# A change to a kernel

A Trainium2 kernel in raw Bass. Each change is traced through the code before it is run; then its result is given, and at the end why.

## The inputs

From the reference program:

~~~python
D_MODEL = 1024
BATCH = 1
SEQ = 512
DEPTH = 1
N_HEADS_A = 8
HEAD_DIM_A = 64
N_IDX_HEADS = 16
IDX_DIM = 64
TOPK_MAX = 256
N_HEADS_B = 8
QK_NOPE_DIM = 64
QK_ROPE_DIM = 32
V_DIM_B = 64
Q_LORA = 384
KV_LORA = 256
D_MIX = N_HEADS_A * HEAD_DIM_A + N_HEADS_B * V_DIM_B
D_FF = 2816
ROPE_THETA = 10000.0
EPS = 1e-6
Q_BLOCK = 128
PROJ_SIZES = (
    N_HEADS_A * HEAD_DIM_A,
    HEAD_DIM_A,
    HEAD_DIM_A,
    N_IDX_HEADS * IDX_DIM,
    IDX_DIM,
    N_IDX_HEADS,
    Q_LORA,
    KV_LORA,
    QK_ROPE_DIM,
)
D_PROJ = sum(PROJ_SIZES)
CTX_LEN = 256
GRID_W = 64
D_CONV = 1024
CONV_W = 3
N_Q_HEADS = 8
N_KV_HEADS = 2
HEAD_DIM = 128
GROUP = N_Q_HEADS // N_KV_HEADS
N_MOD = 9
Q_W = N_Q_HEADS * HEAD_DIM
KV_W = N_KV_HEADS * HEAD_DIM
PIECE_WIDTHS = (D_CONV, D_CONV, D_CONV, Q_W, KV_W, KV_W, 2 * D_MODEL)
D_IN = int(sum(PIECE_WIDTHS))
SPLITS = tuple(int(s) for s in np.cumsum(PIECE_WIDTHS)[:-1])
_drawn_inputs = setup_inputs
def setup_inputs(seed=0):
    out = dict(first_inputs(seed))
    for name, value in second_inputs(seed + 1).items():
        if name != "x":
            out[name + "_2"] = value
    return out
def setup_inputs(seed=0):
    import zlib
    import numpy as np
    out = dict(_drawn_inputs(seed))
    spreads = {}
    factors = {'g_q_lat': 5.279,
     'g_kv_lat': 3.717,
     'ctx_2': 8.0,
     'c_ctx_2': 3.475,
     'b_mod_2': 2.702,
     'norm1_g_2': 3.57,
     'norm3_g_2': 3.589,
     'q_norm_g_2': 8.0,
     'k_norm_g_2': 8.0}
    for name, (base, spread) in spreads.items():
        noise = np.random.default_rng([zlib.crc32(name.encode()), seed]).standard_normal(out[name].shape)
        drawn = base * np.exp(spread * noise) if base else spread * noise
        out[name] = __import__('jax').numpy.asarray(drawn.astype(out[name].dtype))
    for name, factor in factors.items():
        out[name] = (out[name] * factor).astype(out[name].dtype)
    return out
~~~

## The kernel

This version passes the check below. Parts that the changes do not touch are left out, as marked.

~~~python
import concourse.bass as bass
from concourse import mybir
from contextlib import ExitStack
P = 128
F32 = mybir.dt.float32
F32R = mybir.dt.float32r
ACT = mybir.ActivationFunctionType
ALU = mybir.AluOpType
AX = mybir.AxisListType
ds = bass.ds
T, TC, D, DFF = 512, 256, 1024, 2816
KD = D // P
# ... lines 13 to 18 left out
NT = T // P
HA, HB = 8, 8
HC, KVC, TK = 8, 2, T + TC
IDX_HEADS, TOPK = 16, 128
# ... lines 23 to 46 left out
def build(nc, inp, out):
    ctx = ExitStack()
    with ctx:
# ... lines 50 to 57 left out
        NH = sb("NH", [P, KD, T + TC], F32R)
# ... lines 59 to 61 left out
        NL = sb("NL", [P, KD, T + TC], F32R)
# ... lines 63 to 67 left out
        eps, warm = sb("eps", [P, 1]), sb("warm", [P, 1])
        Z, FOLD = sb("Z", [P, ZCOLS]), sb("FOLD", [P, P])
        SA = sb("SA", [P, 2, T + TC])
        VA = sb("VA", [P, 2, T + TC])
# ... lines 72 to 103 left out
        BIAS = sb("BIAS", [P, NT - 1, T], F32, a1)
        CM = sb("CM", [P, T], F32, a1)
# ... lines 106 to 108 left out
        WI = sb("WI", [P, NT, IDX_HEADS], F32, a1)
        early = ExitStack()
        QIH = sb("QIH", [P, 8, T - P], F32R, early)
        KIH, KIL = sb("KIH", [P, T], F32R, early), sb("KIL", [P, T], F32R, early)
        CQ = sb("CQ", [P, 5, T], F32, early)
# ... lines 114 to 117 left out
        VB = sb("VB", [P, NT, HB, P], F32, a1)
# ... lines 119 to 136 left out
        PS = ctx.enter_context(nc.psum_tensor("PS", [P, 8 * 512], F32))
        B = [PS[:, i * 512:(i + 1) * 512] for i in range(8)]
        G, U, CG, CU = (B[0], B[2]), (B[1], B[3]), (B[4], B[6]), (B[5], B[7])
# ... lines 140 to 142 left out
        psum_free = sem("psum_free")
# ... lines 144 to 159 left out
        rope_y, rope_mm, rope_out = sem("rope_y"), sem("rope_mm"), sem("rope_out")
        lat_out = sem("lat_out")
        a_loaded = sem("a_loaded")
        ix_mm, ix_relu, ix_acc = sem("ix_mm"), sem("ix_relu"), sem("ix_acc")
        ix_hi, ix_split = sem("ix_hi"), sem("ix_split")
# ... lines 165 to 180 left out
        act_s, dve_s, pool_s, c2_s = sem("act_s"), sem("dve_s"), sem("pool_s"), sem("c2_s")
        out_s = sem("out_s")
        f_q, f_sq, f_acc, f_mm, f_rms, f_r = (sem(f"f_{c}") for c in ("q", "sq", "acc", "mm", "rms", "r"))
# ... lines 184 to 198 left out
        v_b, pj_b = plan(1), plan(2, 3)
# ... lines 200 to 244 left out
        def wait(eng, s, value):
            if value is not None:
                eng.wait_ge(s, value)
        VF, SF = VA[:, :, :].rearrange("p a t -> p (a t)"), SA[:, :, :].rearrange("p a t -> p (a t)")
        norms = []
        class Norm:
            def __init__(self, src, n, tok, gain, dst=None, shift=None, ready=None, early=False, rows=False):
                self.src, self.n, self.tok, self.gain, self.dst, self.shift = src, n, tok, gain, dst, shift
                self.ready = ready
                self.base, self.no = sum(m.n for m in norms if m.applied), sum(not m.rows for m in norms)
                self.rows, self.sq = rows, sum(m.n for m in norms if not m.rows)
# ... lines 256 to 258 left out
                self.lo, self.lo2 = sum(m.n - len(m.pooled) for m in norms if m.dst), sum(len(m.pooled) for m in norms)
                self.mm, self.acc = sum(m.sums for m in norms), sum(m.n - 2 for m in norms if m.early)
                self.low = sum(m.n for m in norms if m.dst)
                self.cols = tok // P
                self.dg = sum(m.cols for m in norms)
# ... lines 264 to 269 left out
        def scaled(m, k):
            return VF[:, (k % 3) * T:(k % 3 + 1) * T] if m.tok == T else VA[:, k % 2, T:T + TC]
        def low_ready(m, k):
            if k in m.pooled:
                return norm_lo2, m.lo2 + len([x for x in m.pooled if x <= k])
            return norm_lo, m.lo + len([x for x in range(k + 1) if x not in m.pooled])
        def norm_bank(m):
            return B[6] if m is norm_c1 else B[5] if m in (norm_c2, norm_kv, norm_x1) else B[7]
        def squares(m, k):
# ... lines 279 to 285 stand in the diff
        def x_src(k):
            return X[:, k, :]
        def n_dst(k):
            return NH[:, k, 0:T], NL[:, k, 0:T]
        def items_of(n):
            found = []
            for half, t in enumerate(W_IN_TILES[2 * n:2 * n + 2]):
                name, j = t[0], t[1]
                found += {"qi": [("rope", half, VA[:, half, 0:T])] if name == "qi" else None,
# ... lines 295 to 297 left out
            return found
        ITEMS = [items_of(n) for n in range(10)]
        ITEM0 = [sum(len(x) for x in ITEMS[:n]) for n in range(11)]
        COPIED = [[h for h, t in enumerate(W_IN_TILES[2 * n:2 * n + 2]) if t[0] != "lat"] for n in range(10)]
        COPY0 = [sum(len(x) for x in COPIED[:n]) for n in range(11)]
        UNITS = [("b", h, q) for h in range(HB) for q in range(NT)] + [("a", h, q) for q in range(NT) for h in range(HA)]
        PER_GROUP = 8
        NG = len(UNITS) // PER_GROUP
        def q_scores(u):
            kind, h, q = UNITS[u]
            keys = (q + 1) * P
            if kind == "b":
                return QB[0:96, h % 4, q * P:(q + 1) * P], KB[0:96, h % 4, 0:keys], keys
            r = slice((h % 2) * 64, (h % 2) * 64 + 64)
            return QA[r, h // 2, q * P:(q + 1) * P], KA[r, 0:keys], keys
        def pt_of(u):
            kind, h, q = UNITS[u]
            if kind == "b":
                return PT[:, :].rearrange("p (h s q) -> p h s q", h=2, s=NT)[:, h % 2, 0:q + 1, q * P:(q + 1) * P]
            return PT[:, :].rearrange("p (s h q) -> p s h q", s=NT, h=8)[:, 0:q + 1, (h % 2) * 4 + h // 2, :]
        def heads_out(g, n):
# ... lines 319 to 332 stand in the diff
            return (VF[:, (u % 4) * T:(u % 4 + 1) * T] if u % 4 < 3 else SF[:, 2 * T:3 * T])
        def p_slot2(u):
            return (VA, SA)[u % 4 // 2][:, u % 2, :]
        def stat(t, u):
            return t[:, u % 4:u % 4 + 1]
# ... lines 338 to 342 left out
        def pairs_ready(b0):
            return lambda k: ((half_x, TAILS.index(b0 + KD // 2 - 1) + 1) if k == KD - 2
                              else (psum_free, b0 + k // 2 + 1))
        def stream_ready(stages):
            return pairs_ready(stages[-1][1])
        norm_mix = Norm(x_src, KD, T, lambda k: vec("g_mix", k), n_dst, ready=stream_ready(ffn1), early=True)
        norm_q = Norm(lambda k: CQ[:, k, :], 3, T, lambda k: vec("g_q_lat", k), n_dst,
                      ready=lambda k: (lat_out, k + 1))
        norm_kv = Norm(lambda k: CQ[:, 3 + k, :], 2, T, lambda k: vec("g_kv_lat", k), lambda k: n_dst((3, 7)[k]),
                       ready=lambda k: (lat_out, k + 4))
        norm2 = Norm(x_src, KD, T, lambda k: vec("g_ffn2", k), n_dst,
                     ready=pairs_ready(wo_b), early=True)
# ... lines 355 to 360 left out
        def modulated(which, src, tok, dst, ready, early=False, rows=False):
            i, v = MODULATED[which][1] - 1, MODULATED[which][2]
            g = GX if which == 0 else GS[:, which, :]
            return Norm(src, KD, tok, lambda k: g[:, k:k + 1], dst,
                        shift=lambda k: MOD[:, i * KD + k, v:v + 1], ready=ready, early=early, rows=rows)
# ... lines 366 to 370 left out
        norm_out = Norm(x_src, KD, T, lambda k: vec("final", k), None, ready=stream_ready(ffn4), early=True)
        KR = PT2[:, :, :, :].rearrange("p s e q -> p (s e q)")
        KXB = [(G, U)[h][k_b % 2] for h in range(KVC)]
        KCB = [B[5][:, h * TC:(h + 1) * TC] for h in range(KVC)]
        def q_bank(i):
            return (G, U)[i % 2][(q_b + i // 2) % 2]
# ... lines 377 to 383 left out
        def _(sp):
# ... lines 385 to 405 left out
            def gate_up(b0, n, wg, cg, wu, cu, m0=None):
                for b, j, s, _ in stage(sp, b0, n):
                    wait(sp, w_lo, after(b, -1))
# ... lines 409 to 413 left out
            def pairs(b0, n, w, k0, kn, c0, straight=False, m0=None):
                for b, j, s, _ in stage(sp, b0, n, straight):
                    wait(sp, w_lo, after(b, -1))
# ... lines 417 to 433 left out
            for n in range(10):
# ... lines 435 to 442 left out
                if n == 1:
# ... lines 444 to 448 left out
                    sp.dma_start(CM[:, :], inp["causal"]).then_inc(a_loaded, 16)
            s = v_b % 2
            sp.wait_ge(w_lo, v_b - 1)
# ... lines 452 to 491 left out
        def _(pe):
# ... lines 493 to 514 left out
            def norm(m, banks_free):
                norm_sums(m, banks_free)
                norm_spread(m, banks_free)
            def norm_sums(m, banks_free):
                if m is norm_x2:
                    pe.wait_ge(psum_free, banks_free)
                sums = (0, m.n - 1) if m.early else range(m.n)
                for i, k in enumerate(sums):
                    if m.early and k == 0:
                        pe.wait_ge(norm_acc, m.acc + m.n - 2)
                    else:
                        pe.wait_ge(norm_sq, m.sq + k + 1)
                    for t in range(m.cols):
                        last = pe.matmul(norm_bank(m)[:, t:t + 1], squares(m, k)[:, t * P:(t + 1) * P], ones[:, 0:1],
                                         start=i == 0 and t == 0, stop=k == m.n - 1, skip_group_check=True)
                    last.then_inc(norm_mm, 1)
            def norm_spread(m, banks_free):
                wait(pe, psum_free, banks_free)
                warm_up = m.dst and m.tok == T and m.n == KD
                if warm_up:
                    busy(4)
                pe.wait_ge(norm_dg, m.dg + m.cols)
                for t in range(m.cols):
                    pe.matmul(norm_bank(m)[:, t * P:(t + 1) * P], spread(roots(m), t), ident[:, :], start=True, stop=True)\
                        .then_inc(norm_bc, 1)
                if warm_up and m is not norm_x1:
                    busy(5)
            def busy(n):
                for _ in range(n):
                    pe.matmul(B[6][:, 0:P], ident[:, :], ones[:, :], start=True, stop=True)
            def begin(b):
                if isinstance(b, int) and b == 0:
                    pe.wait_ge(first_lo, 1)
# ... lines 548 to 555 stand in the diff
                        pe.wait_ge(norm_hi, m.low + k + 1)
                        pe.matmul(o, wh, xh(k), start=k == 0, stop=False)
                        pe.matmul(o, wl, xh(k), start=False, stop=False)
                        pe.wait_ge(*low_ready(m, k))
                        last = pe.matmul(o, wh, xl(k), start=False, stop=k == kn - 1)
                        continue
                    if ready is not None:
                        pe.wait_ge(ready[0], ready[1] + k + 1)
                    for o, (xh, xl) in zip(outs, xs):
                        pe.matmul(o, wh, xh(k), start=k == 0, stop=False)
                        pe.matmul(o, wh, xl(k), start=False, stop=False)
                    for o, (xh, xl) in zip(outs, xs):
                        last = pe.matmul(o, wl, xh(k), start=False, stop=k == kn - 1)
                return last
            def tiles(outs, wt, xs, kn, ready=None, m=None, within=None, halves=None):
                ks = list(range(kn))
                if halves is not None:
                    ks = ks[halves[0]:] + ks[:halves[0]]
                for i, k in enumerate(ks):
                    if halves is not None and i == KD // 2:
                        pe.wait_ge(*halves[1])
                    if within and k == kn - 2:
# ... lines 578 to 580 left out
                    elif ready is not None:
                        pe.wait_ge(ready[0], ready[1] + k + 1)
                    w = [wt(half, k) for half in range(2)]
                    for x, (xh, xl) in enumerate(xs):
                        for half in range(2):
                            pe.matmul(outs[half][x], w[half][0], xh(k), start=i == 0, stop=False)
                        for half in range(2):
                            pe.matmul(outs[half][x], w[half][1], xh(k), start=False, stop=False)
                    if m is not None:
                        pe.wait_ge(*low_ready(m, k))
                    for x, (xh, xl) in enumerate(xs):
                        for half in range(2):
                            last = pe.matmul(outs[half][x], w[half][0], xl(k), start=False, stop=i == kn - 1)
# ... lines 594 to 599 left out
            def gate_up(b0, n, xs, banks, ready, xu=None, ready_u=None, m=None):
                for b, j, s, _ in stage(pe, b0, n, m is norm_x1):
                    begin(b)
                    def wt(half, k):
                        c = (half * KD + k) * P
                        return WH[s][:, c:c + P], WL[s][:, c:c + P]
# ... lines 606 to 644 left out
            def pairs(b0, n, xs, banks, kn, ready=None, straight=False, also=None, halves=None):
                for b, j, s, _ in stage(pe, b0, n, straight):
                    begin(b)
                    def wt(half, k):
                        c = (k * 2 + half) * P
                        return WH[s][:, c:c + P], WL[s][:, c:c + P]
                    if isinstance(b, int) and b in TAILS:
                        tile(banks[0][s], lambda k: wt(0, k), xs, kn, ready).then_inc(half_mm, 1)
# ... lines 653 to 666 left out
            xcb = [[[G[s][:, :], CG[s][:, 0:TC]] for s in range(2)], [[U[s][:, :], CU[s][:, 0:TC]] for s in range(2)]]
            XS = [part(NH, NL, 0, T)]
            XCS = XS + [part(NH, NL, T, T + TC)]
            HS = [part(HH, HL, 0, T)]
            HCS = HS + [part(HH, HL, T, T + TC)]
            def ffn(stages, m, h0, xs, hs, banks, last=False):
                for c, (kn, (bg, bd)) in enumerate(zip(CHUNKS, stages)):
                    gate_up(bg, kn, xs, banks, None, m=m if c == 0 else None)
                    ctx = m is norm2 and c == 0
                    pairs(bd, KD // 2, hs, banks, kn, (h_split, h0), c == 2 or ctx, ctx_work if ctx else None)
                    h0 += kn
# ... lines 678 to 685 left out
            ffn(ffn1, norm1, H0["ffn1"], XS, HS, xb)
            norm(norm_mix, w_in_b)
            def items(n):
                for i, (kind, half, _) in enumerate(ITEMS[n], ITEM0[n]):
                    y = COPY0[n] + COPIED[n].index(half)
                    src = SA[:, y % 2, 0:T]
                    pe.wait_ge(rope_y, y + 1)
                    if i >= 2:
                        pe.wait_ge(rope_out, i - 1)
# ... lines 695 to 704 left out
            def values(t):
                s = v_b % 2
                if t == 0:
                    begin(v_b)
                    pe.wait_ge(norm_lo, norm_kv.lo + 2)
                if t >= 2:
                    pe.wait_ge(v_out, t - 1)
                for k in range(2):
                    xh, xl = (z[:, (3, 7)[k], t * P:(t + 1) * P] for z in (NH, NL))
                    wh, wl = (z[s][:, k * 512:(k + 1) * 512] for z in (WH, WL))
                    pe.matmul(B[4 + 2 * (t % 2)][:, :], xh, wh, start=k == 0, stop=False)
# ... lines 716 to 758 stand in the diff
                b = pj_b + n
                s = b % 2
                begin(b)
                def q_product(i):
                    if i >= 2:
# ... lines 764 to 771 left out
                for i in range(4):
# ... lines 773 to 789 left out
                    pe.matmul(B[4][0:96, :], PERM[0:96, 1, 1, 0:96], SF[0:96, (i % 2) * T:(i % 2 + 1) * T],
# ... lines 791 to 793 left out
            def scores(u):
                if u >= 2:
                    pe.wait_ge(at_m, u - 1)
                q, k, keys = q_scores(u)
                pe.matmul(B[u % 2][:, 0:keys], q, k, start=True, stop=True).then_inc(at_s, 1)
# ... lines 799 to 891 left out
            for n in range(HC // 2 + 1):
# ... lines 893 to 895 left out
                for half in range(2):
                    def wt(k):
                        c = (k * 2 + half) * P
                        return WH[s][:, c:c + P], WL[s][:, c:c + P]
# ... lines 900 to 912 left out
            for t in range(TK // P):
                if t == 2:
                    head_sums(HC // 2 - 1)
                    head_swaps(HC // 2 - 1)
                    pe.wait_ge(psum_free, v2_b)
# ... lines 918 to 976 left out
        def _(act):
            def split(s, at, b):
                act.wait_ge(w_loaded[1 - s], at)
                wait(act, pe_done, after(b, 0))
                act.activation(WH[1 - s][:, :], RAW[1 - s][:, :], ACT.Copy).then_inc(w_hi, 1)
# ... lines 982 to 986 left out
            def norm_squares(m, k0=0, k1=None):
                for k in range(k0, k1 or m.n):
                    act.wait_ge(*m.ready(k))
                    if m.early and k >= 3:
                        act.wait_ge(norm_acc, m.acc + k - 2)
                    if not m.early and m.n == KD and k >= 2:
                        act.wait_ge(norm_mm, m.mm + k - 1)
                    if m is norm_x1:
                        act.activation(squares(m, k), m.src(k), ACT.Square, scale=QF[:, k:k + 1]).then_inc(norm_sq, 1)
                        if k >= 3:
                            act.wait_ge(f_acc, k - 2)
                        act.activation(FS[:, 1 + k % 2 if k else 0, :], m.src(k), ACT.Square).then_inc(f_sq, 1)
                    else:
                        act.activation(squares(m, k), m.src(k), ACT.Square).then_inc(norm_sq, 1)
            def norm_root(m):
                act.wait_ge(norm_mm, m.mm + m.sums)
                act.activation(roots(m), norm_bank(m)[:, 0:m.cols], ACT.Sqrt, bias=(eps2 if m is norm_x1 else eps)[:, :],
                               scale=1.0 / (m.n * P)).then_inc(norm_rms, 1)
            def norm_high(m, k0=0, k1=None):
                if m.dst:
                    for k in range(k0, k1 or m.n):
                        if m is norm_x1 and k == 3:
                            act.wait_ge(f_mm, 1)
                            act.activation(RF[:, :], B[4][:, 0:NT], ACT.Sqrt, bias=eps[:, :], scale=1.0 / D).then_inc(f_rms, 1)
                        act.wait_ge(norm_x, m.base + k + 1)
                        if m.shift:
                            ins = act.activation(m.dst(k)[0], scaled(m, k), ACT.Identity, bias=m.shift(k))
                        else:
                            ins = act.activation(m.dst(k)[0], scaled(m, k), ACT.Copy)
                        ins.then_inc(norm_hi, 1)
# ... lines 1017 to 1036 left out
            def gate_up(b0, n, tok, func=ACT.Silu, ahead=False, high=None):
                for b, j, s, at in stage(act, b0, n, high is not None, lead=2 if ahead else 0):
# ... lines 1039 to 1043 left out
                    wait(act, psum_free, after(b, -1))
                    if tok > T:
                        act.activation(SA[:, s, T:tok], CG[s][:, 0:tok - T], func)
                    act.activation(SA[:, s, 0:T], G[s][:, :], func).then_inc(gate_done, 1)
# ... lines 1048 to 1052 left out
            def split_and_square(b0, m):
                for b, j, s, at in stage(act, b0, KD // 2, True):
                    if at is not None:
                        split(s, at, b)
                    if j == 0:
                        act.activation(warm[:, :], eps[:, :], ACT.Sqrt)
                        if m is norm_mix:
# ... lines 1060 to 1062 left out
                            act.activation(QF[:, :], QF[:, :], ACT.Sqrt, bias=eps[:, :]).then_inc(f_q, 1)
                    else:
                        norm_squares(m, 2 * j - 2, 2 * j)
# ... lines 1066 to 1075 left out
            def ffn(stages, tok, m, ahead=True):
                for c, (kn, (bg, bd)) in enumerate(zip(CHUNKS, stages)):
                    ctx = m is norm_x1
                    gate_up(bg, kn, tok, ahead=ahead and c == 0, high=norm_c1 if ctx and c == 1 else None)
# ... lines 1080 to 1084 left out
            act.activation(warm[:, :], eps[:, :], ACT.Sqrt)
            for t in range(NT):
# ... lines 1087 to 1089 left out
                act.activation(RT[:, t:t + 1], RT[:, t:t + 1], ACT.Sqrt, bias=eps[:, :], scale=1.0 / D).then_inc(x_rms, 1)
            for h in range(2):
                act.wait_ge((first_loaded, w_loaded[0])[h], 16)
                ins = act.activation(WH[0][:, h * D:(h + 1) * D], RAW[0][:, h * D:(h + 1) * D], ACT.Copy)
                ins.then_inc((first_hi, w_hi)[h], 1)
            norm_high(norm1)
            act.wait_ge(v_loaded, 16)
            for v, name in enumerate(("c", "c_ctx")):
                last = act.activation(CV2[:, :, v], vecs[:, VEC[name][0]:VEC[name][0] + KD], ACT.Silu)
# ... lines 1099 to 1108 stand in the diff
                    if i >= 2:
# ... lines 1110 to 1144 stand in the diff
                for i in range(4):
                    act.wait_ge(pj_mm, 4 * n + i + 1)
                    if n == 0 and i == 0:
                        act.wait_ge(ix_acc, len(INDEX))
                    if 4 * n + i >= 2:
                        act.wait_ge(pj_sw, 4 * n + i - 1)
                    act.activation(SF[0:96, (i % 2) * T:(i % 2 + 1) * T], pj_bank(i), ACT.Copy).then_inc(pj_y, 1)
            def exp(u):
                act.wait_ge(at_m, u + 1)
                keys = (UNITS[u][2] + 1) * P
                p = p_slot(u)[:, 0:keys]
                act.activation(p, p, ACT.Exp, bias=stat(NM, u), scale=-1.0, accum_out=stat(DEN, u))\
                    .then_inc(at_e, 1)
            def normalised(u):
                keys = (UNITS[u][2] + 1) * P
                act.wait_ge(at_d, u + 1)
                p = p_slot(u)[:, 0:keys]
                act.activation(p, p, ACT.Copy, scale=stat(DEN, u)).then_inc(at_r, 1)
            def turned(u):
# ... lines 1164 to 1167 left out
                keys = (UNITS[u][2] + 1) * P
                act.activation(pt_of(u), B[2 + u % 2][:, 0:keys].rearrange("p (s q) -> p s q", q=P), ACT.Copy)\
# ... lines 1170 to 1233 left out
            act.activation(RQ[:, :], B[4][:, 0:HC * NT], ACT.Sqrt, bias=eps[:, :], scale=1.0 / P).then_inc(hn_rms, 1)
# ... lines 1235 to 1275 left out
        def _(dve):
            own = Count(dve_s)
            def split(s, b):
                dve.wait_ge(w_hi, b + 2)
                dve.tensor_tensor(WL[1 - s][:, :], RAW[1 - s][:, :], WH[1 - s][:, :].bitcast(F32),
                                  ALU.subtract).then_inc(w_lo, 1)
# ... lines 1282 to 1289 left out
            def norm_scaled(m, k):
# ... lines 1291 to 1296 left out
                dve.scalar_tensor_tensor(out=o, in0=m.src(k), scalar=m.gain(k), in1=norm_bank(m)[:, 0:m.tok],
                                         op0=ALU.mult, op1=ALU.mult).then_inc(norm_x, 1)
# ... lines 1299 to 1309 left out
            def norm_apply(m):
                for k in range(m.n):
                    norm_scaled(m, k)
                    if m.dst and k:
                        norm_low(m, k - 1)
                    if m is norm_x1 and k == 4:
                        dve.wait_ge(f_rms, 1)
                        dve.reciprocal(RF[:, :], RF[:, :]).then_inc(f_r, 1)
                if m.dst:
                    norm_low(m, m.n - 1)
            def mods(b0, j, s, m0):
# ... lines 1321 to 1324 left out
                if t == 0:
                    wait(dve, mod_z, None if isinstance(j, int) and j + m0 == 0 else j + m0)
# ... lines 1327 to 1337 left out
            def mods_out(b0, j, s, m0):
# ... lines 1339 to 1347 left out
                dve.tensor_reduce(Z[:, z_cols(m0, j)], z[:, 0:nv, :].rearrange("p v (b i) -> p v b i", i=32),
                                  AX.X, ALU.add).then_inc(mod_z, 1)
# ... lines 1350 to 1398 left out
            def gate_up(b0, n, tok, g0, h0, m0=None, low=None):
                for b, j, s, at in stage(dve, b0, n, low is not None, lead=2 if b0 in (ffn3[0][0], ffn2[0][0]) else 0):
# ... lines 1401 to 1416 left out
                    wait(dve, h_split, after(j + h0, -1))
                    if tok > T:
                        dve.tensor_tensor(VA[:, s, T:tok], SA[:, s, T:tok], CU[s][:, 0:tok - T], ALU.mult)
                    dve.tensor_tensor(VA[:, s, 0:T], SA[:, s, 0:T], U[s][:, :], ALU.mult).then_inc(psum_free, 1)
                    mods_out(b0, j, s, m0)
            def down(b0, tok, by, by_ctx, straight=False, m0=None, also=None):
                for b, j, s, at in stage(dve, b0, KD // 2, straight):
# ... lines 1424 to 1427 left out
                    if tail:
                        dve.wait_ge(half_mm, TAILS.index(b) + 1)
                    else:
                        dve.wait_ge(pe_done, b + 1)
                    dve.wait_ge(psum_free, b)
# ... lines 1433 to 1449 left out
                    last.then_inc(psum_free, 1)
                    if also:
                        also(j)
                    if b0 == ffn4[-1][1]:
                        dve.wait_ge(psum_free, b + 1)
# ... lines 1455 to 1458 left out
            def out_scaled(k):
                dve.tensor_scalar(XG[:, k, :], X[:, k, :], vec("final", k), None, ALU.mult).then_inc(xg_done, 1)
            def ffn(stages, tok, name, by, by_ctx=None, last=False):
                g0, h0, m0 = G0[name], H0[name], M0.get(name)
                for c, (kn, (bg, bd)) in enumerate(zip(CHUNKS, stages)):
                    ctx = name == "ffn2"
                    gate_up(bg, kn, tok, g0, h0, m0, norm_c1 if ctx and c == 1 else None)
                    m1 = None if m0 is None or last_mods(name, c) == 1 else m0 + kn
# ... lines 1467 to 1469 left out
                    g0, h0 = g0 + kn, h0 + kn
# ... lines 1471 to 1473 left out
            dve.memset(eps[:, :], EPS).then_inc(c2_s, 1)
# ... lines 1475 to 1486 left out
            norm_apply(norm1)
            dve.wait_ge(w_lo, 1)
            dve.wait_ge(act_s, 1)
            for q in range(4):
                fold = FOLD[:, 0:32]
                if q:
                    own.settle(dve, dve.tensor_tensor(fold, fold, ident[:, q * 32:q * 32 + 32], ALU.add))
                else:
                    own.settle(dve, dve.tensor_copy(fold, ident[:, 0:32]))
            for q in range(1, 4):
# ... lines 1497 to 1509 stand in the diff
                for kind, half, _ in ITEMS[n]:
                    y = (G, U)[half][s]
                    if kind in ("rope", "twice"):
                        wait(dve, ix_split, split_of(n - 1, half) if n else None)
                    if kind == "rope":
                        own.settle(dve, dve.tensor_tensor(VA[:, half, 0:T], y[:, :], TA[:, 0, :], ALU.mult))
                    if kind == "kr":
                        own.settle(dve, dve.tensor_tensor(KPE[64:96, :], y[64:96, :], TB[64:96, 0, :], ALU.mult))
                for half, t in enumerate(W_IN_TILES[2 * n:2 * n + 2]):
                    if t[0] == "lat":
# ... lines 1520 to 1525 stand in the diff
                    if kind in ("wi", "va"):
                        turned = o[:, :].rearrange("p (t c) -> p t c", c=P)
                    if kind == "wi":
                        ins = dve.tensor_scalar(WI[:, :, :], turned[:, :, 96:96 + IDX_HEADS],
                                                float(IDX_HEADS * 64) ** -0.5, None, ALU.mult)
                    elif kind == "va":
                        dve.tensor_copy(VAP[:, :, 0, 0:64], turned[:, :, 64:128])
                        ins = dve.tensor_copy(VAP[:, :, 1, 64:128], turned[:, :, 64:128])
                    else:
                        r, tab = (slice(64, 96), TB) if kind == "kr" else (slice(0, P), TA)
                        if kind == "twice":
                            own.settle(dve, dve.tensor_tensor(VA[:, half, 0:T], B[6 + i % 2][:, :], TA[:, 0, :], ALU.mult))
                        own.settle(dve, dve.tensor_tensor(RB[r, :], o[r, :], tab[r, 1, :], ALU.mult))
                        a, d = (KPE[r, :], KPE[r, :]) if kind == "kr" else (VA[r, half, 0:T], dst)
                        ins = dve.tensor_tensor(d, a, RB[r, :], ALU.add)
# ... lines 1541 to 1560 stand in the diff
                    for r in range(TOPK // 8):
                        own.inc(dve.max(M8[:, :], acc))
                        n = own.n
                        yield
                        dve.wait_ge(dve_s, n)
                        own.inc(dve.match_replace(acc, M8[:, :], acc, 3 * NEG * 1e7))
# ... lines 1567 to 1569 left out
                    own.settle(dve, dve.tensor_scalar(acc, acc, 2 * NEG * 1e7, NEG, ALU.is_gt, ALU.mult))
            dve.wait_ge(ix_acc, len(INDEX))
            dve.wait_ge(v_out, NT)
            dve.sem_inc(psum_free, 1)
            dve.wait_ge(kb_copied, 4)
            def project(n):
                b = pj_b + n
                split(b % 2, b)
                for i in range(4):
# ... lines 1579 to 1581 left out
                    own.settle(dve, dve.tensor_tensor(RB[0:96, :], pj_bank(i), TB[0:96, 0, :], ALU.mult))
                    dve.wait_ge(pj_sw, 4 * n + i + 1)
                    own.settle(dve, dve.tensor_tensor(QB[0:96, i, :], B[4][0:96, :], TB[0:96, 1, :], ALU.mult))
                    dve.tensor_tensor(QB[0:96, i, :], QB[0:96, i, :], RB[0:96, :], ALU.add).then_inc(pj_out, 1)
                    dve.wait_ge(pj_out, 4 * n + i + 1)
                dve.sem_inc(psum_free, 1)
            def masked(u):
                kind, h, q = UNITS[u]
                keys = (q + 1) * P
# ... lines 1591 to 1593 left out
                bias = CM[:, (NT - 1 - q) * P:T] if kind == "b" or q == 0 else BIAS[:, q - 1, 0:keys]
                scale = float(96 if kind == "b" else 64) ** -0.5
                dve.tensor_tensor_reduce(out=p_slot(u)[:, 0:keys], in0=B[u % 2][:, 0:keys], in1=bias,
                                         scale=-scale, scalar=-3 * NEG * 1e7, op0=ALU.add, op1=ALU.min,
                                         accum_out=stat(NM, u)).then_inc(at_m, 1)
            def inverse(u):
# ... lines 1600 to 1602 left out
                else:
                    p = p_slot(u)[:, 0:(UNITS[u][2] + 1) * P]
                    own.settle(dve, dve.reciprocal(stat(DEN, u), stat(DEN, u)))
                    dve.tensor_scalar(p, p, stat(DEN, u), None, ALU.mult).then_inc(at_q, 1)
# ... lines 1607 to 1638 left out
            for b, j, s, at in stage(dve, conv_b, KD):
# ... lines 1640 to 1642 left out
                dve.tensor_tensor(VA[:, s, 1:T + 1], SA[:, s, 0:T], U[s][:, :], ALU.mult).then_inc(psum_free, 1)
                dve.wait_ge(psum_free, b + 1)
                o = M[:, ds(j, 1), :].rearrange("p a t -> p (a t)")
                for tap in range(3):
                    w = vecs[:, ds(j + (VEC["conv"][0] + tap * KD), 1)]
                    src = VA[:, s, tap:tap + T]
                    if tap == 0:
                        dve.tensor_scalar(o, src, w, None, ALU.mult).then_inc(conv_s, 1)
# ... lines 1651 to 1658 left out
            for b, j, s, at in stage(dve, bg_b, KD // 2, True):
# ... lines 1660 to 1669 left out
                last.then_inc(psum_free, 1)
            dve.wait_ge(psum_free, gc_b)
            for b, j, s, at in stage(dve, gc_b, KD):
# ... lines 1673 to 1675 left out
                dve.tensor_tensor(M[:, ds(j, 1), :].rearrange("p a t -> p (a t)"), SA[:, s, 0:T], U[s][:, :],
                                  ALU.mult).then_inc(psum_free, 1)
            for b, j, s, at in stage(dve, ga_b, KD // 2):
                split(s, b)
                dve.wait_ge(ga_done, j + 1)
                dve.sem_inc(psum_free, 1)
            dve.wait_ge(b_loaded, 32)
            def turned_by(dst, h, swapped, ready, n):
                own.settle(dve, dve.tensor_tensor(RB[:, :], VA[:, h, 0:T], TX[:, 0, :], ALU.mult))
                dve.wait_ge(ready, n)
# ... lines 1686 to 1694 left out
            for h in range(KVC):
                dve.wait_ge(hk_sq, h + 1)
                dve.tensor_scalar(VA[:, h, 0:T], KXB[h], vec("k_norm"), None, ALU.mult).then_inc(hk_z, 1)
            dve.wait_ge(hk_sq, 2 * KVC)
            for h in range(KVC):
                dve.tensor_scalar(KT[:, h, 0:TC], KCB[h], vec("k_norm"), None, ALU.mult).then_inc(hk_z, 1)
            dve.wait_ge(hk_z, 2 * KVC)
            for b in range(q_b, v2_b):
                n = b - q_b
                split(b % 2, b)
                if n == 0:
                    for h in range(KVC):
                        turned_by(KT[:, h, TC:TK], h, KXB[h], hk_sw, h + 1)
                    dve.sem_inc(psum_free, 1)
# ... lines 1709 to 1712 left out
                for i in (2 * n, 2 * n + 1):
                    dve.wait_ge(hn_sq, i + 1)
                    dve.tensor_scalar(VA[:, i % 2, 0:T], q_bank(i), vec("q_norm"), None, ALU.mult).then_inc(hn_z, 1)
                dve.wait_ge(hn_z, 2 * n + 2)
                dve.sem_inc(psum_free, 1)
            split(v2_b % 2, v2_b)
            for t in range(TK // P):
# ... lines 1720 to 1723 left out
                if t in (3, 4):
                    h = t - 3
                    dve.tensor_tensor(KT[:, h, TC:TK], KT[:, h, TC:TK], KR[:, h * T:(h + 1) * T], ALU.mult)
                    dve.tensor_tensor(KT[:, h, 0:TC], KT[:, h, 0:TC], KR[:, 2 * T + h * TC:2 * T + (h + 1) * TC],
                                      ALU.mult).then_inc(hk_out, 1)
# ... lines 1729 to 1732 left out
            dve.sem_inc(psum_free, 1)
            def maximum2(u):
# ... lines 1735 to 1741 left out
                dve.tensor_scalar(nm, nm, q_root(g, e, q), None, ALU.mult).then_inc(at2_m, 1)
            def normalised2(u):
# ... lines 1744 to 1747 left out
                dve.tensor_scalar(p, p, d, None, ALU.mult).then_inc(at2_r, 1)
# ... lines 1749 to 1762 left out
            for b, j, s, at in stage(dve, ba_b, KD // 2, True):
# ... lines 1764 to 1772 left out
                last.then_inc(psum_free, 1)
# ... lines 1774 to 1784 left out
        def _(pool):
            def hidden(b0, n, tok, g0):
                for b, j, s, _ in stage(pool, b0, n):
                    pool.wait_ge(psum_free, b + 1)
# ... lines 1789 to 1793 left out
            def ffn(stages, tok, g0):
                for kn, (bg, bd) in zip(CHUNKS, stages):
                    hidden(bg, kn, tok, g0)
                    g0 += kn
            def branch(b0, h_to, l_to, y0):
                for b, j, s, _ in stage(pool, b0, KD // 2, True):
                    pool.wait_ge(psum_free, b + 1)
# ... lines 1801 to 1806 left out
            def final_sum(k):
# ... lines 1808 to 1810 left out
                pool.tensor_tensor(FS[:, 0, :], FS[:, 0, :], FS[:, 1 + k % 2, :], ALU.add).then_inc(f_acc, 1)
            def norm(m):
                for k in range(1, m.n - 1):
                    pool.wait_ge(norm_sq, m.sq + k + 1)
                    if k > 1:
                        pool.wait_ge(norm_acc, m.acc + k - 1)
                    pool.tensor_tensor(squares(m, 0), squares(m, 0), squares(m, k), ALU.add).then_inc(norm_acc, 1)
# ... lines 1818 to 1832 left out
            for i in range(9):
                n, half = divmod(i, 2)
                pool.wait_ge(rope_out, ITEM0[n] + half + 1)
                c0 = P if i < 8 else 0
                y, hi = VA[:, half, c0:T], QIH[:, i, :] if i < 8 else KIH[:, :]
                pool.tensor_copy(hi, y).then_inc(ix_hi, 1)
                pool.wait_ge(ix_hi, i + 1)
                if i < 8:
                    pool.tensor_tensor(low_of(i, 1, 2), y[:, 0:P], hi[:, 0:P].bitcast(F32), ALU.subtract)\
                        .then_inc(ix_split, 1)
                    pool.tensor_tensor(low_of(i, 2, 4), y[:, P:3 * P], hi[:, P:3 * P].bitcast(F32), ALU.subtract)\
                        .then_inc(ix_split, 1)
# ... lines 1845 to 1850 stand in the diff
            for i in range(4):
                pool.tensor_copy(KB[64:96, i, :], KPE[64:96, :]).then_inc(kb_copied, 1)
                pool.wait_ge(kb_copied, i + 1)
            norm(norm2)
            lows(norm2)
# ... lines 1856 to 1924 left out
~~~

## The check

Each version is built for the chip and then run in the instruction-level simulator with its race detector on. The run must end, and the outputs must be finite and agree with the reference within bounds. A version can fail by a data race, a semaphore race, a deadlock, NaN or inf, wrong values, a read of memory that it has not written, or a refusal by the build. The simulator fills memory that was never written with NaN and refuses most reads of bytes that still belong to an earlier tile.

## Change 1, to the kernel above

~~~diff
--- before.py
+++ after.py
@@ -279,7 +279,7 @@
             if m is norm_q:
                 return SF[:, k * T:(k + 1) * T]
             if m is norm_kv:
-                return VF[:, k * T:(k + 1) * T]
+                return SF[:, k * T:(k + 1) * T]
             if m.tok < T:
                 return SA[:, k % 2, T:T + TC]
             return VA[:, 0, 0:m.tok] if m.early and k == 0 else SA[:, k % 2, 0:m.tok]
@@ -319,14 +319,31 @@
             if g < 4:
                 return n[:, 4 + g, 0:T]
             return n[:, 0:4, (g - 4) * P:(g - 3) * P]
-        INDEX = [(q, h) for h in range(IDX_HEADS) for q in range(1, NT)]
+        INDEX = [(1 + i % 3, 2 * hp + i % 2) for hp in range(IDX_HEADS // 2) for i in range(6)]
+        IN_W = {6: ((0, 1), (1, 1), (1, 4)), 7: ((0, 1), (1, 1), (1, 4)),
+                8: ((0, 1), (0, 4), (1, 0), (1, 2), (1, 5)), 9: ((0, 1), (0, 5))}
+        IX0 = {n: sum(2 * len(IN_W[m]) for m in IN_W if m < n) for n in range(6, 11)}
+        N1 = IX0[10]
+        IX_BANK = [(6, 7)[i % 2] if i < IX0[8] else (4, 5)[i % 2] if i >= IX0[9] else (6, 7, 4, 5)[(i - IX0[8]) % 4]
+                   for i in range(N1)] + [i % 4 for i in range(len(INDEX) - N1)]
+        def ix_relu_slot(n):
+            if n < N1:
+                return VB[:, :, :, :].rearrange("p t h c -> p (t h c)")[:, (n % 8) * T:(n % 8 + 1) * T]
+            return SF[:, ((n - N1) % 3) * T:((n - N1) % 3 + 1) * T]
+        def ix_bank_free(n):
+            found = [i for i in range(n) if IX_BANK[i] == IX_BANK[n]]
+            return found[-1] + 1 if found else None
+        def ix_slot_free(n):
+            if n < N1:
+                return n - 7 if n >= 8 else None
+            return n - 2 if n - N1 >= 3 else None
         def low_of(j, q0, q1):
             if q0 == 1:
                 return NL[:, 2 + j // 2, T + (j % 2) * P:T + (j % 2 + 1) * P]
             return NH[:, j, T + (q0 - 2) * P:T + (q1 - 2) * P]
         def split_of(n, half):
             return 2 * min(2 * n + half + 1, 8) + (1 if n > 3 else 0)
-        IX_V = 24
+        IX_V = N1 + 8
         AHEAD = 3
         BY_ACT = 48
         def p_slot(u):
@@ -548,8 +565,10 @@
                     return
                 pe.wait_ge(w_lo, b + 1)
                 wait(pe, psum_free, after(b, -1))
-            def tile(outs, wt, xs, kn, ready=None, m=None):
+            def tile(outs, wt, xs, kn, ready=None, m=None, between=None):
                 for k in range(kn):
+                    if between:
+                        between(k)
                     wh, wl = wt(k)
                     if m is not None:
                         (o,), ((xh, xl),) = outs, xs
@@ -716,43 +735,59 @@
                     pe.matmul(B[4 + 2 * (t % 2)][:, :], xh, wl, start=False, stop=False)
                     last = pe.matmul(B[4 + 2 * (t % 2)][:, :], xl, wh, start=False, stop=k == 1)
                 last.then_inc(v_mm, 1)
+            def index_pair(n):
+                if n == 0:
+                    pe.wait_ge(ix_split, 17)
+                    pe.wait_ge(rope_out, ITEM0[5])
+                if n == IX0[8] + 2:
+                    pe.wait_ge(rope_out, ITEM0[10])
+                if n == N1:
+                    pe.wait_ge(psum_free, v_b)
+                for i in (n, n + 1):
+                    wait(pe, ix_relu, ix_bank_free(i))
+                for x in range(3):
+                    for i in (n, n + 1):
+                        q, h = INDEX[i]
+                        r, keys = slice((h % 2) * 64, (h % 2) * 64 + 64), (q + 1) * P
+                        qh, ql = QIH[r, h // 2, (q - 1) * P:q * P], low_of(h // 2, q, q + 1)[r]
+                        last = pe.matmul(B[IX_BANK[i]][:, 0:keys], ql if x == 2 else qh,
+                                         (KIL if x == 1 else KIH)[r, 0:keys], start=x == 0, stop=x == 2)
+                        if x == 2:
+                            last.then_inc(ix_mm, 1)
             for n in range(10):
                 b = w_in_b + n
                 s = b % 2
                 begin(b)
+                def index_between(half):
+                    def between(k):
+                        if n in IN_W and (half, k) in IN_W[n]:
+                            index_pair(IX0[n] + 2 * IN_W[n].index((half, k)))
+                        if n == 9 and k == 6:
+                            pe.wait_ge(ix_relu, IX0[9])
+                            norm_sums(norm_q, None)
+                    return between
                 def wt(half, k):
                     c = (half * KD + k) * P
                     return WH[s][:, c:c + P], WL[s][:, c:c + P]
                 if n == 0:
                     last = tiles(((G[s][:, :],), (U[s][:, :],)), wt, XS, KD, m=norm_mix)
                 for half in range(len(W_IN_TILES[2 * n:2 * n + 2])) if n else ():
-                    last = tile(((G, U)[half][s][:, :],), lambda k: wt(half, k), XS, KD)
+                    last = tile(((G, U)[half][s][:, :],), lambda k: wt(half, k), XS, KD, between=index_between(half))
                     if half == 0:
                         if n == 1:
                             pe.wait_ge(a_loaded, 64)
                         if len(W_IN_TILES[2 * n:2 * n + 2]) == 2:
                             items(n - 1)
                 last.then_inc(pe_done, 1)
-            pe.wait_ge(rope_out, ITEM0[10])
-            norm_sums(norm_q, None)
+            norm_spread(norm_q, None)
+            pe.wait_ge(ix_relu, N1)
             norm_sums(norm_kv, None)
-            pe.wait_ge(psum_free, v_b)
-            pe.wait_ge(ix_split, 17)
-            for n, (q, h) in enumerate(INDEX):
-                if n >= 4:
-                    pe.wait_ge(ix_relu, n - 3)
-                r = slice((h % 2) * 64, (h % 2) * 64 + 64)
-                o, keys = B[n % 4][:, 0:(q + 1) * P], (q + 1) * P
-                qh, ql = QIH[r, h // 2, (q - 1) * P:q * P], low_of(h // 2, q, q + 1)[r]
-                pe.matmul(o, qh, KIH[r, 0:keys], start=True, stop=False)
-                pe.matmul(o, qh, KIL[r, 0:keys], start=False, stop=False)
-                pe.matmul(o, ql, KIH[r, 0:keys], start=False, stop=True).then_inc(ix_mm, 1)
-                if n == 2:
-                    norm_spread(norm_q, None)
-                elif n == 3:
+            for n in range(N1, len(INDEX), 2):
+                if n == N1 + 4:
                     norm_spread(norm_kv, None)
-                elif n >= IX_V and n % 2 == 0 and n < IX_V + 2 * NT:
+                if n >= IX_V and n < IX_V + 2 * NT:
                     values((n - IX_V) // 2)
+                index_pair(n)
             pe.wait_ge(v_out, NT)
             pe.sem_inc(pe_done, 1)
             def project(n):
@@ -1099,10 +1134,23 @@
             last.then_inc(act_s, 1)
             ffn(ffn1, T, norm_mix, ahead=False)
             norm(norm_mix, w_in_b)
+            def index_relu(n):
+                act.wait_ge(ix_mm, n + 1)
+                wait(act, ix_acc, ix_slot_free(n))
+                keys = (INDEX[n][0] + 1) * P
+                act.activation(ix_relu_slot(n)[:, 0:keys], B[IX_BANK[n]][:, 0:keys], ACT.Relu).then_inc(ix_relu, 1)
             for n in range(10):
                 b = w_in_b + n
                 if n:
                     split(b % 2, loaded(b, 1), b)
+                if n == 8:
+                    act.activation(warm[:, :], eps[:, :], ACT.Sqrt)
+                    act.wait_ge(rope_out, ITEM0[10])
+                    norm_squares(norm_q, 0, 2)
+                elif n == 9:
+                    norm_squares(norm_q, 2, 3)
+                for i in range(IX0.get(n, 0), IX0.get(n + 1, 0) if n in IN_W else 0):
+                    index_relu(i)
                 for i, half in enumerate(COPIED[n], COPY0[n]):
                     if i == COPY0[n]:
                         act.wait_ge(pe_done, b + 1)
@@ -1110,35 +1158,26 @@
                         done = [ITEM0[m] + len([x for x in ITEMS[m] if x[1] <= h]) for m in range(10) for h in COPIED[m]]
                         act.wait_ge(rope_mm, done[i - 2])
                     act.activation(SA[:, i % 2, 0:T], (G, U)[half][b % 2][:, :], ACT.Copy).then_inc(rope_y, 1)
-                if n == 8:
-                    act.activation(warm[:, :], eps[:, :], ACT.Sqrt)
-                    act.wait_ge(rope_out, ITEM0[10])
-                    norm_squares(norm_q, 0, 2)
-                elif n == 9:
-                    norm_squares(norm_q, 2, 3)
+                if n == 9:
+                    norm_root(norm_q)
                     norm_squares(norm_kv, 0, 1)
             norm_squares(norm_kv, 1, 2)
-            norm_root(norm_q)
             norm_root(norm_kv)
+            norm_high(norm_q)
             split(v_b % 2, loaded(v_b, 1), v_b)
-            for n, (q, h) in enumerate(INDEX):
-                act.wait_ge(ix_mm, n + 1)
-                if n >= 3:
-                    act.wait_ge(ix_acc, n - 2)
-                act.activation(SF[:, (n % 3) * T:(n % 3) * T + (q + 1) * P], B[n % 4][:, 0:(q + 1) * P], ACT.Relu)\
-                    .then_inc(ix_relu, 1)
-                if n == 2:
-                    norm_high(norm_q)
+            for n in range(N1, len(INDEX)):
+                if n == N1 + 4:
                     norm_high(norm_kv)
                 elif n == IX_V:
                     act.wait_ge(v_zero, 1)
-                if n >= IX_V + 2 and n % 2 == 0 and n < IX_V + 2 + 2 * NT:
-                    t = (n - IX_V - 2) // 2
+                if n >= IX_V and n % 2 == 0 and n < IX_V + 2 * NT:
+                    t = (n - IX_V) // 2
                     act.wait_ge(v_mm, t + 1)
                     v = B[4 + 2 * (t % 2)][:, :].rearrange("p (h b c) -> p h b c", h=4, b=2)
                     o = VB[:, t, :, :].rearrange("p (h b) c -> p h b c", b=2)
                     act.activation(o[:, :, 0, 0:64], v[:, :, 0, :], ACT.Copy)
                     act.activation(o[:, :, 1, 64:128], v[:, :, 1, :], ACT.Copy).then_inc(v_out, 1)
+                index_relu(n)
             def project(n):
                 b = pj_b + n
                 split(b % 2, loaded(b, 1), b)
@@ -1497,13 +1536,25 @@
                 dve.tensor_copy(FOLD[:, q * 32:q * 32 + 32], FOLD[:, 0:32])
             ffn(ffn1, T, "ffn1", lambda t: 0.5)
             norm(norm_mix)
+            def index_sum(n):
+                q, h = INDEX[n]
+                keys = (q + 1) * P
+                acc = BIAS[:, q - 1, 0:keys]
+                dve.wait_ge(ix_relu, n + 1)
+                if n >= 3:
+                    dve.wait_ge(ix_acc, n - 2)
+                dve.scalar_tensor_tensor(out=acc, in0=ix_relu_slot(n)[:, 0:keys], scalar=WI[:, q, h:h + 1],
+                                         in1=acc if n >= 3 else CM[:, (NT - 1 - q) * P:T],
+                                         op0=ALU.mult, op1=ALU.add).then_inc(ix_acc, 1)
             for n in range(10):
                 b = w_in_b + n
                 s = b % 2
-                split(s, b)
                 if n == 0:
+                    split(s, b)
                     dve.wait_ge(a_loaded, 64)
                     own.settle(dve, dve.memset(VAP[:, :, :, :], 0.0))
+                for i in range(IX0.get(n, 0), IX0.get(n + 1, 0) if n in IN_W else 0):
+                    index_sum(i)
                 dve.wait_ge(pe_done, b + 1)
                 for i, half in enumerate(COPIED[n], COPY0[n]):
                     dve.wait_ge(rope_y, i + 1)
@@ -1520,6 +1571,8 @@
                         own.settle(dve, dve.tensor_copy(CQ[:, t[1], :], (G, U)[half][s][:, :]))
                         dve.sem_inc(lat_out, 1)
                 dve.sem_inc(psum_free, 1)
+                if n < 9:
+                    split(1 - s, b + 1)
                 for i, (kind, half, dst) in enumerate(ITEMS[n], ITEM0[n]):
                     dve.wait_ge(rope_mm, i + 1)
                     o = B[4 + i % 2]
@@ -1541,20 +1594,15 @@
                     ins.then_inc(rope_out, 1)
                     dve.wait_ge(rope_out, i + 1)
             norm_inverse(norm_q)
+            norm_apply(norm_q)
             norm_inverse(norm_kv)
-            norm_apply(norm_q)
+            for n in range(N1, N1 + 4):
+                index_sum(n)
             dve.wait_ge(norm_lo, norm_q.lo + 3)
             norm_apply(norm_kv)
             split(v_b % 2, v_b)
-            for n, (q, h) in enumerate(INDEX):
-                keys = (q + 1) * P
-                acc = BIAS[:, q - 1, 0:keys]
-                dve.wait_ge(ix_relu, n + 1)
-                if h:
-                    dve.wait_ge(ix_acc, n - 2)
-                dve.scalar_tensor_tensor(out=acc, in0=SF[:, (n % 3) * T:(n % 3) * T + keys], scalar=WI[:, q, h:h + 1],
-                                         in1=acc if h else CM[:, (NT - 1 - q) * P:T],
-                                         op0=ALU.mult, op1=ALU.add).then_inc(ix_acc, 1)
+            for n in range(N1 + 4, len(INDEX)):
+                index_sum(n)
             def select():
                 for q in range(1, NT):
                     acc = BIAS[:, q - 1, 0:(q + 1) * P]
@@ -1845,6 +1893,7 @@
                 else:
                     pool.tensor_tensor(KIL[:, :], y, hi.bitcast(F32), ALU.subtract).then_inc(ix_split, 1)
             pool.wait_ge(a_loaded, 64)
+            pool.wait_ge(ix_acc, N1)
             pool.memset(VB[:, :, :, :], 0.0).then_inc(v_zero, 1)
             pool.wait_ge(norm_lo, norm_kv.lo + 2)
             pool.wait_ge(v_zero, 1)
~~~

### Trace

1. Hunks in order.
- `squares(norm_kv, k)` moves from VF to `SF[:, k*T:(k+1)*T]`.
- `INDEX` is reordered. `IN_W`, `IX0`, `N1`, `IX_BANK`, relu slots in VB or SF, and two free-count helpers are new. `IX_V` changes.
- PE `tile` gains `between`. `index_pair` runs inside w_in stages 6 to 9 on banks 4 to 7, and the norm_q and norm_kv sums and spreads move.
- ACT: `index_relu` runs in stages 6 to 9, and squares, root and high move.
- DVE: `index_sum` is new, `split` moves later in the loop body with b+1, and inverse/apply are reordered.
- Pool: the VB memset now also waits `ix_acc` N1.

2. Constants. `IN_W` holds 3, 3, 5, 2 pairs, so IX0 = 0, 6, 12, 22, 26 and N1 = 26. `len(INDEX)` = 8·6 = 48 and IX_V = 34. Six entries of hp=0 are (1,0),(2,1),(3,0),(1,1),(2,0),(3,1): every (q,h) once. Since q = 1+n%3, entry n-3 has the same q, and entries 0 to 2 seed from CM. `index_sum` waits `ix_acc, n - 2`, which is exactly the completion of n-3. D_PROJ of 2416 fills 19 tiles, so stage 9 has one tile, matching `IN_W[9]` using half 0 only.

3. Banks before N1. 0 to 11 use 6,7; 12 to 21 use 6,7,4,5,6,7,4,5,6,7; 22 to 25 use 4,5,4,5. Could they meet the rope outputs in `B[4 + i % 2]` or the "twice" results in `B[6+i%2]`? Entry 0 waits `rope_out, ITEM0[5]`, and the "twice" tiles hold the index and attention keys, before the attention queries and latents. Entry 14, the first on bank 4, waits `rope_out, ITEM0[10]`. Reuse: entry 2 waits ix_relu 1, entry 12 waits 11 (bank 6 last held 10), entry 22 waits 19 (bank 4 held 18). The G and U accumulations stay in banks 0 to 3, so an open group is not cleared.

4. Two heads of a pair sit on rows 0-63 and 64-127, so they are different row tiles. The Trainium skill's TensorE tiling and PSUM notes forbid two row tiles writing one bank concurrently. Even n always has even h and takes bank 6, 4, 0 or 2; odd n takes 7, 5, 1 or 3. Each pair therefore writes separate banks, and a reused bank is preceded by a relu wait.

5. Norm banks. norm_q sums go to B[7] at stage 9, k=6, after `pe.wait_ge(ix_relu, IX0[9])` = 22; entry 21 was the last on bank 7. norm_kv uses B[5] after ix_relu 26; entry 25 was last there. Values use B[4] and B[6], both evacuated by then. From 26 on, banks 0 to 3 are guarded by `psum_free, v_b`.

6. Relu slots. VB has 4·8·128 = 4096 fp32 columns, eight slots of 512. Entry 8 waits ix_acc 1 (slot 0 read); entry 25 waits 18. Could VB still belong to an earlier phase at stage 6? Its allocation neighbours are left out. The old memset wrote VB right after Pool's 17th `ix_split` and a_loaded 64; the first relu follows ix_mm 1, which follows `pe.wait_ge(ix_split, 17)`, and PE waited a_loaded 64 in stage 1. The new writes therefore start no earlier in the dependency order than the old memset allowed. The memset now waits ix_acc 26, which covers each VB relu and each read. ACT value writes follow v_zero at n=34.

7. SF. Rope copies occupy `SA[:, y%2, 0:T]`; norm_q squares overwrite them only after `rope_out, ITEM0[10]`. norm_kv square 0 comes after `norm_root(norm_q)`, which waits for all norm_q sums, so PE has read slot 0. Relu 26 writes SF slot 0 after `norm_root(norm_kv)` has waited for the kv sums. Relu 29 waits ix_acc 27, the read of entry 26. With kv squares out of VF, `scaled(norm_q, k)` in VA no longer meets them.

8. DVE split. Stage 0 still calls `split(s, b)`. At the end of n it calls `split(1 - s, b + 1)`, waiting w_hi b+3 and writing WL[s]. PE has finished stage b by pe_done b+1. Does blocking there before the rope items form a cycle? w_hi b+3 comes from ACT's first action in n+1, needing pe_done of stage n and ACT's stage-n copies. Those copies need rope_mm of earlier items, which PE issues in stage n; their rope_out needs are met by DVE at the end of n-1. The dependencies go backward only. The ninth moved call, at n=8, supplies v_b's low half, so none is missing or duplicated.

9. Stage 6 by hand. ACT splits, then relus 0 to 5. PE does pair 0 at (0,1), then items(5), which need rope_y from ACT iteration 5 and rope_out from DVE iteration 4, both past; then pairs 2 and 4. DVE sums 0 to 5 and only then waits pe_done. Stage 7 repeats with items(6). Stage 8: squares for norm_q 0 and 1 need lat_out 2 from DVE iteration 7, then relus 12 to 21. Stage 9: square 2 needs lat_out 3 from iteration 8, before PE's k=6 wait. No loop appears.

10. Tail. PE spreads norm_q; this needs the DVE inverse, fed by the ACT root in iteration 9. kv square 1 needs lat_out 5 from DVE iteration 9; kv sums, ACT root, then `norm_high(norm_q)` meet DVE's `norm_apply(norm_q)`. NH and NL chunks 0 to 2 are rewritten only after stage 9. DVE sums 26 to 29, PE spreads kv at n=30, ACT highs at n=30, and DVE applies after 29: all three agree. Values run at 34, 36, 38, 40; ACT evacuates t before relu n; values(2) at 38 waits v_out 1, issued by ACT at 34.

11. The removed PE waits (`ix_split` 17, `rope_out`, `psum_free` v_b) all reappear inside `index_pair`. `project` on ACT still waits ix_acc 48 before SF, and DVE waits v_out and ix_acc before freeing PSUM. WI is written in items(4), settled by the `rope_out` wait, before sum 0.

12. No fault survives. The riskiest access is the early relu output in VB; `pool.wait_ge(ix_acc, N1)` and the slot wait n-7 close it. The remaining risk is in omitted helper lines such as norm_inverse and the allocations. The forecast is a pass.

Verdict before the run: it passes the check (chance of passing: 87 in 100).

### Result

The version passed the check. It also gave the right result on a Trainium2 chip.

## Why change 1 passed

A near version failed with a data race:

~~~text
PsumBankConflict: PSUM bank conflict (core 0): PE WRITE(PS) and the earlier DVE READ(PS) both use PSUM bank 4, partitions 0-31, and nothing orders them: the earlier instruction is DVE instruction #477 and engine PE is only synchronized with DVE instructions through #474.
Prior Instruction I-13452 : DVE TensorTensor wait:S[rope_mm]>=17 out=[dt.float32@RB_set:[[512, 128], [1, 512]]] in=[dt.float32@PS_set+2048:[[4096, 128], [1, 512]], dt.float32@TA_set+512:[[1024, 128], [1, 512]]] op=AluOpType.mult  update:S[dve_s]++1
[cut]
~~~

From that version to this one:

~~~diff
--- before.py
+++ after.py
@@ -325,5 +325,5 @@
         IX0 = {n: sum(2 * len(IN_W[m]) for m in IN_W if m < n) for n in range(6, 11)}
         N1 = IX0[10]
-        IX_BANK = [(6, 7)[i % 2] if i < IX0[8] else (4, 5)[i % 2] if i >= IX0[9] else 4 + (i - IX0[8]) % 4
+        IX_BANK = [(6, 7)[i % 2] if i < IX0[8] else (4, 5)[i % 2] if i >= IX0[9] else (6, 7, 4, 5)[(i - IX0[8]) % 4]
                    for i in range(N1)] + [i % 4 for i in range(len(INDEX) - N1)]
         def ix_relu_slot(n):
@@ -740,4 +740,6 @@
                     pe.wait_ge(ix_split, 17)
                     pe.wait_ge(rope_out, ITEM0[5])
+                if n == IX0[8] + 2:
+                    pe.wait_ge(rope_out, ITEM0[10])
                 if n == N1:
                     pe.wait_ge(psum_free, v_b)
~~~

The most fragile place is PSUM bank 4, shared by DVE's rope reads (`o = B[4 + i % 2]`) and the index products now issued inside the w_in stages. The call `split(1 - s, b + 1)` at the end of DVE iteration n prepares stage n+2, and it stands before that iteration's item reads. The `w_lo` wait in `begin` for stage 8 therefore no longer orders PE behind the rope reads of DVE iteration 6.

In the near version entry 12 took bank `4 + (i - IX0[8]) % 4` = 4 at stage 8, (half 0, k 1), with no `rope_out` wait and no earlier index entry in that bank. The message names the DVE read in bank 4 (`rope_mm`>=17, item 16) and says that PE is synchronized only through #474, three before #477. That #474 is the early split is likely, not shown.

Here entries 12 and 13 take banks 6 and 7, guarded by relu counts 11 and 12. Bank 4 is first used by entry 14, after `pe.wait_ge(rope_out, ITEM0[10])`, which covers every item read. The rule comes from the message, and the PSUM page of the Trainium skill agrees: two engines on one bank and quadrant must be ordered.

The trace in hindsight. The forecast was right. Step 3 decided it: entry 14 is the first on bank 4 and waits for `ITEM0[10]`, with 12 and 13 on 6 and 7. Step 8 followed the moved split for a cycle and for missing calls, but did not note that it takes away PE's ordering behind DVE's item reads, which makes the new wait necessary. Step 12 named the early relu output in VB as the riskiest access, whereas the near version failed on bank 4. The layout of the tiles in steps 3 and 9, the allocation neighbours in step 6 and `norm_inverse` in step 10 rested on left-out lines. The pass settles those doubts for this kernel, and the chip result was also right.

To carry over. When a DVE step that signals PE is moved ahead of PSUM reads on the same queue, recheck every PE write that relied on that signal, bank by bank, and find the explicit wait that covers the last read before the first new write.
